# Two-layer transformer trunk: retention, mLSTM and squared-ReLU MLP phases

A Trainium2 kernel in Tile, and a series of changes to it. Each change is traced through the code, then its result is given.

The kernel keeps 256 tokens of width 2048 in `x_sb` and a transposed copy in `hT`, whose columns 0 to S hold float32r high parts and S to 2S low parts. Each phase appends steps to one list. Most steps run TensorE matmuls on weight chunks that were loaded into `raw` and split into `wh` and `wl`, and ScalarE and VectorE evacuate the PSUM tiles. `later(delay, fn)` places work a given number of steps ahead, so that attention and normalisation run between the weight blocks. Per-head results are transposed into `zT` and multiplied by `out_slice` and `out_last` into `yacc`, which is then added to `x_sb`. Tile orders engines by the recorded reads and writes, and a tag's `bufs` count bounds how many of its tiles are live at once.

## The inputs

The reference program's inputs, by name, type and shape:

~~~text
x: float32 [1, 256, 2048]
positions: int32 [1, 256]
norm_g: float32 [2, 4, 2048]
ret_w_in: float32 [1, 2048, 12288]
ret_w_out: float32 [1, 4096, 2048]
mlstm_w_in: float32 [1, 2048, 6160]
mlstm_b_gate: float32 [1, 16]
mlstm_norm_g: float32 [1, 2048]
mlstm_w_out: float32 [1, 2048, 2048]
mlp_w1: float32 [2, 2048, 8192]
mlp_w2: float32 [2, 8192, 2048]
~~~

## The kernel

This version passes the check below. Parts that the changes do not touch are left out, as marked.

~~~python
from contextlib import ExitStack
import numpy as np
import concourse.bass as bass
import concourse.tile as tile
from concourse import mybir
from concourse.masks import make_identity
from concourse._compat import with_exitstack
F32 = mybir.dt.float32
F32R = mybir.dt.float32r
BF16 = mybir.dt.bfloat16
I32 = mybir.dt.int32
AF = mybir.ActivationFunctionType
ALU = mybir.AluOpType
AX = mybir.AxisListType
PSUM = bass.MemoryType.PSUM
P = 128
D = 2048
KT = D // P
S = 256
EPS = 1e-6
MAGIC = 12582912.0
TWO_PI = float(np.float32(2.0 * np.pi))
HALF = float(np.float32(0.49999997))
KA = 2
KB = 2 * KA
UN = 4 // KA
CE = KA * 512
KG = 4 * KA
SPLIT = 9
RAW = 4
# ... lines 31 to 34 left out
NV = 11
NG = 3
PACE = 1.5
X0 = 9
XN = 1
WARM = 14
EARLY = 4
RH, RV = 8, 4096
MV, MG = 2048, 6144
# ... lines 44 to 52 left out
def trunk(ctx, tc, x, xt, positions, gcols, grows, w_rqk, w_rvg, w_ro, w_mqk, w_mvo, w_mg, b_gate,
          mg_cols, w_mo, w1a, w1b, w2, inv_freq, decay, out):
    nc = tc.nc
    const = ctx.enter_context(tc.tile_pool(name="const", bufs=1))
    wp = ctx.enter_context(tc.tile_pool(name="wp", bufs=SPLIT))
    work = ctx.enter_context(tc.tile_pool(name="work", bufs=1))
    small = ctx.enter_context(tc.tile_pool(name="small", bufs=3))
    dram = ctx.enter_context(tc.tile_pool(name="dram", bufs=1, space=bass.MemoryType.DRAM))
    psA = ctx.enter_context(tc.tile_pool(name="psA", bufs=4, space=PSUM))
    psB = ctx.enter_context(tc.tile_pool(name="psB", bufs=4, space=PSUM))
    gc_0 = const.tile([P, KT], F32, name="gc_0")
    nc.scalar.dma_start(out=gc_0, in_=gcols[:, 0:KT])
    gc_sb = const.tile([P, 2, 4, KT], F32, name="gc_sb")
    nc.gpsimd.dma_start(out=gc_sb.rearrange("p a b k -> p (a b k)"), in_=gcols)
    ident = const.tile([P, P], F32, name="ident")
    make_identity(nc, ident)
    neg_half = const.tile([P, 4], F32, name="neg_half")
    nc.gpsimd.memset(neg_half, -0.5)
    ones = const.tile([P, 2, 2, 2], F32, name="ones")
    nc.gpsimd.memset(ones, 1.0)
    x_sb = const.tile([P, 2, D], F32, name="x_sb")
    yacc = const.tile([P, 2, D], F32, name="yacc")
    hT_room = const.tile([P, 128 + KT * 2 * S], F32R, name="hT")
    hT = hT_room[:, 72:72 + KT * 2 * S].rearrange("p (k s) -> p k s", s=2 * S)
    rs = const.tile([P, 2, 2], F32, name="rs")
    rrow = const.tile([P, S], F32, name="rrow")
    xt_sb = [work.tile([P, KT // 2, S], F32, tag="zT", name="xt_sb", bufs=2) for _ in range(2)]
    def load_xt(k0, k1, queue):
        queue.dma_start(out=xt_sb[k0 // 8][:, k0 % 8:(k1 - 1) % 8 + 1, :], in_=xt[:, k0:k1, :])
    def load_x(t, nb):
        sl = slice(nb * 512, (nb + 1) * 512)
        nc.sync.dma_start(out=x_sb[:, t, sl], in_=x[t * P:(t + 1) * P, sl])
    mg_sb = const.tile([P, KT], F32, name="mg_sb")
    nc.gpsimd.dma_start(out=mg_sb, in_=mg_cols)
    bg_sb = const.tile([8, 2], F32, name="bg_sb")
# ... lines 88 to 91 left out
    def chunk(load):
        loads.append(load)
        return len(loads) - 1
    def step(fn, *ids):
        steps.append((ids, fn))
    now = [0]
    due = []
    def later(delay, fn):
        due.append((now[0] + delay, fn))
    def load_w(w):
        return lambda raw, queue: queue.dma_start(out=raw, in_=w)
    def mm_a(ps, xt, kt0, t, w, first, last, cols=slice(0, 512)):
        wh = w[0].rearrange("p (t c) -> p t c", c=512)
        wl = w[1].rearrange("p (t c) -> p t c", c=512)
        for i in range(KA):
# ... lines 107 to 110 left out
            nc.tensor.matmul(ps, xl, wh[:, i, cols], start=False, stop=last and i == KA - 1)
    def upper_b(ps, xt, kt0, wh, first, last):
        wh = wh.rearrange("p (t c) -> p t c", c=256)
        for i in range(KB):
            for j in range(2):
                nc.tensor.matmul(ps[j], wh[:, i, j * P:(j + 1) * P], xt[:, kt0 + i, :],
                                 start=first and i == 0, stop=last and i == KB - 1)
    def lower_b(ps, xt, kt0, wl):
        wl = wl.rearrange("p (t c) -> p t c", c=256)
        for i in range(KB):
            for j in range(2):
                nc.tensor.matmul(ps[j][:, 0:S], wl[:, i, j * P:(j + 1) * P], xt[:, kt0 + i, 0:S],
                                 start=False, stop=False)
    def halves(dst, ps):
        nc.scalar.copy(dst, ps[:, S:2 * S])
        nc.vector.tensor_tensor(dst, ps[:, 0:S], dst, op=ALU.add)
    def acc_tile():
        return psA.tile([P, 512], F32, tag="acc", name="acc")
    def block_a(w, evac, skew=False, before=None, tile=acc_tile):
        n = KT // KA
        ids = [chunk(load_w(w[c])) for c in range(n)]
        box = {}
        def part(t, c, ws):
            if c == 0:
                box[t] = tile()
            mm_a(box[t], hT, KA * c, t, ws[0], c == 0, c == n - 1)
        def opening(c, ws):
            wh, wl = (w.rearrange("p (t c) -> p t c", c=512) for w in ws[0])
            if c == 0:
                for t in range(2):
                    box[t] = tile()
            for low, w in ((0, wh), (S, wh), (0, wl)):
                for i in range(KA):
                    for t in range(2):
                        nc.tensor.matmul(box[t], hT[:, KA * c + i, low + t * P:low + (t + 1) * P], w[:, i],
                                         start=c + i + low == 0 and w is wh, stop=False)
        def upper(t, c, w):
            for i in range(KA):
                xh = hT[:, KA * c + i, t * P:(t + 1) * P]
                for low in range(2):
                    nc.tensor.matmul(box[t], xh, w[low][:, i * 512:(i + 1) * 512],
                                     start=c + i + low == 0, stop=False)
        def lower(t, c, w):
            for i in range(KA):
                nc.tensor.matmul(box[t], hT[:, KA * c + i, S + t * P:S + (t + 1) * P],
                                 w[0][:, i * 512:(i + 1) * 512], start=False, stop=False)
        if skew:
            for t in range(2):
                for c in range(n):
                    def go(ws, t=t, c=c):
                        if c == 0:
                            box[t] = tile()
                            upper(t, 0, ws[0])
                        elif c == 1:
                            upper(t, 1, ws[1])
                            lower(t, 0, ws[0])
                            lower(t, 1, ws[1])
                        else:
                            part(t, c, ws)
                        if c == n - 1:
                            evac(box[t], t)
                    step(go, *(ids[0:2] if c == 1 else [ids[c]]))
        else:
            for c in range(n):
                if before is not None:
                    step(lambda ws, c=c: before(c))
                def go(ws, c=c):
                    if c < EARLY and before is not None:
                        opening(c, ws)
                    else:
                        for t in range(2):
                            part(t, c, ws)
                    if c == n - 1:
                        for t in range(2):
                            evac(box[t], t)
                step(go, ids[c])
    def block_b(w, evac, between={}):
        n = KT // KB
        ids = [chunk(load_w(w[c])) for c in range(n)]
        box = []
        turns = (((0, 0),), ((0, 1), (1, 0)), ((1, 1), (1, 2), (1, 3)), ((0, 2), (0, 3)))
        for k, turn in enumerate(turns):
            used = sorted({c for _, c in turn})
            def go(ws, k=k, turn=turn, used=used):
                if not box:
                    box.extend([acc_tile(), acc_tile()])
                for low, c in turn:
                    w = ws[used.index(c)][low]
                    if low:
                        lower_b(box, hT, KB * c, w)
                    else:
                        upper_b(box, hT, KB * c, w, c == 0, c == n - 1)
                if k == len(turns) - 1:
                    evac(box)
            step(go, *[ids[c] for c in used])
            if k in between:
                step(lambda ws, f=between[k]: f())
    def out_slice(w, zt, first, between={}):
        for nb in range(4):
            box = {}
            for c in range(UN):
                i = chunk(load_w(w[nb, c]))
                def go(ws, nb=nb, c=c, box=box):
                    z = zt()
                    for t in range(2):
                        if c == 0:
                            box[t] = acc_tile()
                        mm_a(box[t], z, KA * c, t, ws[0], c == 0, c == UN - 1)
                    if c < UN - 1:
                        return
                    for t in range(2):
                        dst = yacc[:, t, nb * 512:(nb + 1) * 512]
                        if first:
                            nc.scalar.copy(dst, box[t])
                        else:
                            nc.vector.tensor_tensor(dst, box[t], dst, op=ALU.add)
                step(go, i)
                if UN * nb + c in between:
                    step(lambda ws, f=between[UN * nb + c]: f())
    def out_last(w, zt, layer, which, gcol, final):
        ids = [[chunk(load_w(w[nb, c])) for c in range(UN)] for nb in range(4)]
        state = {"ps": {}, "ss": {}}
        def finish(t, i, lo, hi):
            last = hi == D
            if last:
                pre = small.tile([P, 1], F32, tag="v", name="pre")
                nc.vector.tensor_reduce(pre, state["ss"][t][:, 0:i], axis=AX.X, op=ALU.add)
                nc.vector.tensor_scalar(pre, pre, 1.0 / D, EPS, op0=ALU.mult, op1=ALU.add)
            y = yacc[:, t, lo:hi]
            nc.vector.tensor_tensor(y, state["ps"][t][:, 0:hi - lo], y, op=ALU.add)
            g = state["rows"][lo // 1024][:, lo % 1024:(hi - 1) % 1024 + 1]
            ss = state["ss"][t][:, i:i + 1]
            if not last:
                later(1, lambda: (square_sum(y, ss),
                                  nc.gpsimd.tensor_tensor(y, y, g, op=ALU.mult)))
            else:
                square_sum(y, ss)
                m = small.tile([P, 1], F32, tag="m", name="m")
                nc.vector.scalar_tensor_tensor(m, ss, 1.0 / D, pre, op0=ALU.mult, op1=ALU.add)
                r = small.tile([P, 1], F32, tag="r", name="r")
                nc.gpsimd.tensor_tensor(r, m, neg_half[:, 0:1], op=ALU.pow)
                nc.vector.tensor_tensor(y, y, g, op=ALU.mult)
                residual(t, r, gcol, final)
        def piece(ts, i, lo, hi):
            nb, cols = lo // 512, slice(lo % 512, (hi - 1) % 512 + 1)
            for c in range(UN):
                def go(ws, c=c):
                    z = zt()
                    if lo == 0 and c == 0:
                        if 0 in ts:
                            load_rows(state, layer, which)
                        for t in ts:
                            state["ss"][t] = small.tile([P, 5], F32, tag="ss", name="ss")
                    for t in ts:
                        if c == 0:
                            state["ps"][t] = acc_tile()
                        mm_a(state["ps"][t][:, 0:hi - lo], z, KA * c, t, ws[0], c == 0, c == UN - 1, cols)
                    if c == UN - 1:
                        for t in ts:
                            finish(t, i, lo, hi)
# ... lines 271 to 278 left out
    def load_rows(state, layer, which):
        rows = []
        for i, tag in enumerate(("vh", "vb")):
            r = work.tile([P, 1032 if tag == "vh" else 1024], F32, tag=tag, name="rows")
# ... lines 283 to 286 left out
        state["rows"] = rows
    def split_scaled(src, r, h, l):
        nc.scalar.mul(h, src, r)
        nc.vector.scalar_tensor_tensor(l, src, r, h.bitcast(F32), op0=ALU.mult, op1=ALU.subtract)
    def weigh(ps, w, j):
        pt = work.tile([P, 384], F32, tag="rs", name="pt")
        nc.vector.tensor_tensor(pt, ps, w, op=ALU.mult)
        h = work.tile([P, 384], F32R, tag="s%d" % j, name="pth")
        l = work.tile([P, 384], F32R, tag="s%d" % (2 + j), name="ptl")
        nc.scalar.copy(h, pt)
        nc.vector.tensor_tensor(l, pt, h.bitcast(F32), op=ALU.subtract)
        return h, l
    def mm_pv(ps, pt, sl, vh, vl, first, last):
        nc.tensor.matmul(ps, pt[0][:, sl], vh, start=first, stop=False)
        nc.tensor.matmul(ps, pt[0][:, sl], vl, start=False, stop=False)
        nc.tensor.matmul(ps, pt[1][:, sl], vh, start=False, stop=last)
    def warm_up():
        a = small.tile([P, 1], F32, tag="v", name="warm")
        nc.vector.memset(a, 0.0)
        nc.scalar.mul(a, a, 1.0)
        b = work.tile([P, 512], BF16, tag="rc", name="idle")
        nc.vector.memset(b, 0.0)
        ps = psA.tile([P, 512], F32, tag="acc", name="idle_ps")
        for _ in range(WARM):
            nc.tensor.matmul(ps, b[:, 0:P], b, start=True, stop=True)
    def square_sum(src, acc):
        junk = work.tile([P, 512], BF16, tag="rc", name="junk")
        nc.scalar.activation(junk[:, 0:src.shape[-1]], src, AF.Square, accum_out=acc)
    def rstd_many(ss, n, k):
        m = small.tile([P, k], F32, tag="mm", name="mm")
        nc.vector.tensor_scalar(m, ss, 1.0 / n, EPS, op0=ALU.mult, op1=ALU.add)
        r = small.tile([P, k], F32, tag="rm", name="rm")
        nc.gpsimd.tensor_tensor(r, m, neg_half[:, 0:k], op=ALU.pow)
        return r
    def rstd_of(ss, n, parts=4, out=None):
        v = small.tile([P, 1], F32, tag="v", name="v")
# ... lines 323 to 325 left out
        m = small.tile([P, 1], F32, tag="m", name="m")
        nc.vector.tensor_scalar(m, ss, 1.0 / n, EPS, op0=ALU.mult, op1=ALU.add)
        if out is None:
            out = small.tile([P, 1], F32, tag="r", name="r")
        nc.gpsimd.tensor_tensor(out, m, neg_half[:, 0:1], op=ALU.pow)
        return out
    def residual(t, r, gcol, final):
        def add(nb):
            sl = slice(nb * 512, (nb + 1) * 512)
            if final and t and nb == 0:
                nc.scalar.mul(yacc[:, t, sl], yacc[:, t, sl], r)
                nc.gpsimd.tensor_tensor(x_sb[:, t, sl], yacc[:, t, sl], x_sb[:, t, sl], op=ALU.add)
            else:
                nc.vector.scalar_tensor_tensor(x_sb[:, t, sl], yacc[:, t, sl], r, x_sb[:, t, sl],
                                               op0=ALU.mult, op1=ALU.add)
        for nb in range(4):
            if final:
                add(nb)
            else:
                later(nb + t, lambda nb=nb: add(nb))
        if final:
            for i, nb in enumerate((1, 2, 3, 0)):
                sl = slice(nb * 512, (nb + 1) * 512)
                (nc.scalar if i % 2 else nc.sync).dma_start(out=out[t * P:(t + 1) * P, sl], in_=x_sb[:, t, sl])
        if not final:
            pre_norm(t, gcol, D1 if t else D0)
            if t == 0:
                held.update(range(now[0], now[0] + 5))
                slow.update(range(now[0] + 5, now[0] + 15))
    def pre_norm(t, gcol, delays):
        for nb in range(4):
            later(delays[nb], lambda nb=nb: turn_x(t, nb, gcol))
        later(delays[4], lambda: norm(t))
    def turn_x(t, nb, gcol):
        transpose_split(x_sb[:, t, nb * 512:(nb + 1) * 512], hT, 4 * nb, t, gcol)
    def norm(t):
        ss = small.tile([P, 4], F32, tag="ss2", name="ss2")
        for nb in range(4):
            later(nb, lambda nb=nb: square_sum(x_sb[:, t, nb * 512:(nb + 1) * 512], ss[:, nb:nb + 1]))
        def finish():
            rstd_of(ss, D, out=rs[:, t, 0:1])
            nc.gpsimd.tensor_scalar(rs[:, t, 1:2], rs[:, t, 0:1], 0.5, None, op0=ALU.mult)
        later(5, finish)
    def row_scale():
        ps = psB.tile([P, S], F32, tag="b", name="rr")
        for t in range(2):
            nc.tensor.matmul(ps[:, t * P:(t + 1) * P], rs[:, t, 0:1].broadcast_to([P, P]), ident,
                             start=True, stop=True)
        nc.scalar.copy(rrow, ps)
    def transpose_split(src, dst, kt0, t, gcol=None):
        ps = psB.tile([P, 4, P], F32, tag="b", name="tr")
        for i in range(4):
            nc.tensor.transpose(ps[:, i, :], src[:, i * P:(i + 1) * P], ident)
        hs = slice(t * P, (t + 1) * P)
        ls = slice(S + t * P, S + (t + 1) * P)
        if gcol is None:
            h = dst[:, kt0:kt0 + 4, hs]
            nc.scalar.copy(h, ps)
            nc.vector.tensor_tensor(dst[:, kt0:kt0 + 4, ls], ps, h.bitcast(F32), op=ALU.subtract)
        else:
            for i in range(4):
                nc.scalar.mul(dst[:, kt0 + i, hs], ps[:, i, :], gcol[:, kt0 + i:kt0 + i + 1])
            for i in range(4):
                h = dst[:, kt0 + i, hs]
                g = gcol[:, kt0 + i:kt0 + i + 1]
                nc.vector.scalar_tensor_tensor(dst[:, kt0 + i, ls], ps[:, i, :], g, h.bitcast(F32),
                                               op0=ALU.mult, op1=ALU.subtract)
    def z_tile():
        return work.tile([P, 4, 2 * S], F32R, tag="zT", name="zT", bufs=2)
    cos = const.tile([P, S], F32, name="cos")
    sin = const.tile([P, S], F32, name="sin")
    inv = small.tile([P, 1], F32, tag="inv", name="inv", bufs=1)
    nc.gpsimd.dma_start(out=inv, in_=inv_freq)
    pos_i = work.tile([P, S], I32, tag="z", name="pos_i", bufs=2)
    nc.gpsimd.dma_start(out=pos_i, in_=positions.partition_broadcast(P))
    def make_rotary():
        def tmp(nm):
            tag = {"ang": "s0", "al": "s2", "acc": "s3", "rnd": "q", "frac": "rs"}[nm]
            return work.tile([P, S], F32, tag=tag, name=nm)
        ang = tmp("ang")
        nc.vector.tensor_copy(ang, pos_i)
        nc.vector.tensor_scalar(ang, ang, inv, None, op0=ALU.mult)
        ahr = work.tile([P, S], F32R, tag="s1", name="ahr")
        nc.vector.tensor_copy(ahr, ang)
        ah = ahr.bitcast(F32)
        al = tmp("al")
        nc.vector.tensor_tensor(al, ang, ah, op=ALU.subtract)
        p = inv_two_pi_parts(5)
        acc = tmp("acc")
        rnd = tmp("rnd")
        nc.vector.tensor_scalar(acc, ah, p[4], None, op0=ALU.mult)
        for src, c in ((al, p[3]), (ah, p[3]), (al, p[2])):
            nc.vector.scalar_tensor_tensor(acc, src, c, acc, op0=ALU.mult, op1=ALU.add)
        frac = tmp("frac")
        def fold(src, c):
            nc.vector.tensor_scalar(rnd, src, c, MAGIC, op0=ALU.mult, op1=ALU.add)
            nc.vector.tensor_scalar(rnd, rnd, MAGIC, None, op0=ALU.subtract)
            nc.vector.scalar_tensor_tensor(frac, src, c, rnd, op0=ALU.mult, op1=ALU.subtract)
            nc.vector.tensor_tensor(acc, acc, frac, op=ALU.add)
        def angle(dst, shift):
            if shift:
                nc.vector.tensor_scalar(acc, acc, shift, None, op0=ALU.add)
            nc.vector.tensor_scalar(rnd, acc, MAGIC, None, op0=ALU.add)
            nc.vector.tensor_scalar(rnd, rnd, MAGIC, None, op0=ALU.subtract)
            nc.vector.tensor_tensor(frac, acc, rnd, op=ALU.subtract)
            nc.vector.tensor_scalar(frac, frac, HALF, -HALF, op0=ALU.min, op1=ALU.max)
            nc.scalar.activation(dst, frac, AF.Sin, scale=TWO_PI)
        for n, (src, c) in enumerate(((ah, p[2]), (al, p[1]), (ah, p[1]), (al, p[0]), (ah, p[0]))):
            later(2 + n, lambda src=src, c=c: fold(src, c))
        later(8, lambda: angle(sin, 0.0))
        later(9, lambda: angle(cos, 0.25))
        later(10, scale_rotary)
    def scale_rotary():
        row_scale()
        nc.vector.tensor_tensor(cos, cos, rrow, op=ALU.mult)
        nc.vector.tensor_tensor(sin, sin, rrow, op=ALU.mult)
    def spread(scores, values, turn, first, last):
        def go():
            values()
            later(4, lambda: turn(0))
            later(5 if last else 6, lambda: turn(1))
        return {0: scores, 2: go} if last else {2: scores, 5: go} if first else {1: scores, 3: go}
    def retention_phase(layer):
        live = [dict() for _ in range(RH)]
        def v_evac(h):
            def go(ps, t):
                if t == 0:
                    live[h]["vh"] = work.tile([P, 1032], F32R, tag="vh", name="vh")
                    live[h]["vl"] = work.tile([P, 1032], F32R, tag="vl", name="vl")
                sl = slice(t * 512, (t + 1) * 512)
                split_scaled(ps, rs[:, t, 0:1], live[h]["vh"][:, sl], live[h]["vl"][:, sl])
            return go
        def g_evac(h):
            def go(ps, t):
                if t == 0:
                    live[h]["g"] = work.tile([P, 1024], F32, tag="vb", name="g")
                nc.scalar.activation(live[h]["g"][:, t * 512:(t + 1) * 512], ps, AF.Silu,
                                     scale=rs[:, t, 0:1])
            return go
        def qk_evac(h, nm, scale):
            def go(ps):
                a = work.tile([P, 2, S], F32, tag="rc", name="rc")
                b = work.tile([P, 2, S], F32, tag="rs", name="rs")
                r = work.tile([P, 2, S], F32, tag=nm, name=nm)
                for j in range(2):
                    halves(r[:, j], ps[j])
                    for dst, f in ((a, cos), (b, sin)):
                        if scale == 1.0:
                            nc.vector.tensor_tensor(dst[:, j], r[:, j], f, op=ALU.mult)
                        else:
                            nc.vector.scalar_tensor_tensor(dst[:, j], r[:, j], scale, f,
                                                           op0=ALU.mult, op1=ALU.mult)
                nc.gpsimd.tensor_tensor(r[:, 0, :], a[:, 0, :], b[:, 1, :], op=ALU.subtract)
                nc.gpsimd.tensor_tensor(r[:, 1, :], a[:, 1, :], b[:, 0, :], op=ALU.add)
                live[h][nm] = r
                if nm == "q":
                    dc = work.tile([P, 384], F32, tag="w", name="dc", bufs=2)
                    nc.gpsimd.dma_start(out=dc, in_=decay[h])
                    live[h]["dc"] = dc
            return go
        def attn(h, last=False):
            L = live[h]
            def scores():
                ps = psB.tile([P, 384], F32, tag="b", name="sc")
# ... lines 490 to 494 left out
            def values():
                mv = small.tile([P, 2, 2], F32, tag="mv", name="mv")
                pv = []
                for t in range(2):
                    ps = psB.tile([P, 512], F32, tag="b", name="pv")
                    pairs = ((0, 0),) if t == 0 else ((128, 0), (256, 1))
                    for i, (c, m) in enumerate(pairs):
                        sl = slice(m * 512, (m + 1) * 512)
                        mm_pv(ps, L["pt"], slice(c, c + P), L["vh"][:, sl], L["vl"][:, sl],
                              i == 0, i == len(pairs) - 1)
                    pv.append(ps)
                for t in range(2):
                    st = small.tile([P, 6], F32, tag="st", name="st")
                    nc.vector.bn_stats(st, pv[t])
                    nc.vector.bn_aggr(mv[:, t, :], st)
                r = rstd_many(mv[:, :, 1], 1.0, 2)
                def scale():
                    L["z"] = []
                    for t in range(2):
                        z = work.tile([P, 512], F32, tag="z", name="z", bufs=2)
                        nc.vector.tensor_scalar(z, pv[t], mv[:, t, 0:1], r[:, t:t + 1],
                                                op0=ALU.subtract, op1=ALU.mult)
                        nc.vector.tensor_tensor(z, z, L["g"][:, t * 512:(t + 1) * 512], op=ALU.mult)
                        L["z"].append(z)
                later(1, scale)
            def turn(t):
                if t == 0:
                    L["zT"] = z_tile()
                transpose_split(L["z"][t], L["zT"], 0, t)
            return spread(scores, values, turn, h == 0, last)
        def in_v(h):
            block_a(w_rvg[h], v_evac(h))
        def in_g(h):
            block_a(w_rvg[RH + h], g_evac(h))
        def in_qk(h, between={}):
            block_b(w_rqk[h], qk_evac(h, "q", 1.0), between)
            block_b(w_rqk[RH + h], qk_evac(h, "k", 0.0625), {k - 4: f for k, f in between.items()})
        v_evac0, g_evac0 = v_evac(0), g_evac(0)
        def start(c):
            for low in range(2):
                for kt in (2 * c, 2 * c + 1):
                    src = xt_sb[kt // 8][:, kt % 8, :]
                    g = gc_0[:, kt:kt + 1]
                    if low:
                        nc.vector.scalar_tensor_tensor(hT[:, kt, S:2 * S], src, g, hT[:, kt, 0:S].bitcast(F32),
                                                       op0=ALU.mult, op1=ALU.subtract)
                    elif c < EARLY:
                        nc.vector.tensor_scalar(hT[:, kt, 0:S], src, g, None, op0=ALU.mult)
                    else:
                        nc.scalar.mul(hT[:, kt, 0:S], src, g)
            if c == 0:
                later(N0, lambda: norm(0))
                later(N1, lambda: norm(1))
        block_a(w_rvg[0], lambda ps, t: later(NV, lambda: v_evac0(ps, t)), before=start,
                tile=lambda: psB.tile([P, 512], F32, tag="b", name="acc0"))
        step(lambda ws: make_rotary())
        block_a(w_rvg[RH], lambda ps, t: later(NG, lambda: g_evac0(ps, t)))
        in_qk(0)
        for h in range(1, RH):
# ... lines 554 to 556 left out
            if h < RH - 1:
                out_slice(w_ro[h - 1], lambda h=h: live[h - 1]["zT"], h == 1)
        out_slice(w_ro[RH - 2], lambda: live[RH - 2]["zT"], False, attn(RH - 1, True))
        out_last(w_ro[RH - 1], lambda: live[RH - 1]["zT"], layer, 1,
                 gc_sb[:, layer, 2, :], False)
    def mlstm_phase(layer):
        G = 4
        live = [dict() for _ in range(G)]
        gt = {}
        def gates():
            n = KT // KG
            box = []
            for c in range(n):
                def go(ws, c=c):
                    if c == 0:
                        box.append(acc_tile())
                    wh = ws[0][0].rearrange("p (t c) -> p t c", c=P)
                    for i in range(KG):
                        nc.tensor.matmul(box[0], wh[:, i], hT[:, KG * c + i, :], start=c + i == 0,
                                         stop=c == n - 1 and i == KG - 1)
                    if c == n - 1:
                        gate_math(box[0])
                if c == n - 1:
                    step(lambda ws: row_scale())
                i = chunk(load_w(w_mg[c]))
                packed_ids.add(i)
                step(go, i)
        def gate_math(ps):
            tags = {"e": "s0", "u": "s1", "d": "s2", "ln": "s3", "ig": "rc", "fg": "rs", "M": "s1",
                    "bc": "s2", "a": "s0", "mo": "s3", "ab": "rs"}
            def t8(nm):
                return work.tile([P, S], F32, tag=tags[nm], name=nm)[0:8]
            one8 = work.tile([P, P], F32, tag="z", name="one8", bufs=2)[0:8]
            nc.gpsimd.memset(one8, 1.0)
            b15 = small.tile([8, 2], F32, tag="b15", name="b15", bufs=1)
            nc.vector.tensor_scalar(b15, bg_sb, 1.0 / 15.0, None, op0=ALU.mult)
            ig, fg = t8("ig"), t8("fg")
            raw = work.tile([P, S], F32, tag="s0", name="graw")
            low = work.tile([P, S], F32, tag="s1", name="glow")
# ... lines 596 to 623 left out
            mn = small.tile([8, 1], F32, tag="mn", name="mn", bufs=1)
# ... lines 625 to 628 left out
            Md = dram.tile([8, S], F32, name="Md")
            nc.gpsimd.dma_start(out=Md, in_=M)
            gt.update(a=a, ab=ab, Md=Md, mo=mo)
        def gate_cols():
            ps = psB.tile([P, 5, 8], F32, tag="b", name="gc")
# ... lines 634 to 636 left out
            ac = const.tile([P, 3, 8], F32, name="ac")
            en = const.tile([P, 2, 8], F32, name="en")
# ... lines 639 to 642 left out
        def v_evac(g):
            def go(ps, t):
                if t == 0:
                    for nm, one in (("vh", 1.0), ("vl", 0.0)):
                        v = work.tile([P, 1032], F32R, tag=nm, name=nm)
                        live[g][nm] = v.rearrange("p (t h c) -> p t h c", t=2, h=2)
                        nc.gpsimd.tensor_scalar(live[g][nm][:, :, :, 256:258], ones, one, None,
                                                op0=ALU.mult)
                split_scaled(ps.rearrange("p (h c) -> p h c", h=2), rs[:, t, 0:1],
                             live[g]["vh"][:, t, :, 0:256], live[g]["vl"][:, t, :, 0:256])
            return go
        def o_evac(g):
            def go(ps, t):
                if t == 0:
                    live[g]["o"] = work.tile([P, 1024], F32, tag="vb", name="o")
                o = live[g]["o"][:, t * 512:(t + 1) * 512]
                nc.scalar.activation(o, ps, AF.Tanh, scale=rs[:, t, 1:2])
                nc.gpsimd.tensor_scalar(o, o, 0.5, 0.5, op0=ALU.mult, op1=ALU.add)
            return go
        def qk_evac(g, nm, scale):
            def go(ps):
                r = work.tile([P, 2, S], F32, tag=nm, name=nm)
                for j in range(2):
                    halves(r[:, j], ps[j])
                    if scale is None:
                        nc.vector.tensor_tensor(r[:, j], r[:, j], rrow, op=ALU.mult)
                    else:
                        nc.vector.scalar_tensor_tensor(r[:, j], r[:, j], scale, rrow,
                                                       op0=ALU.mult, op1=ALU.mult)
                live[g][nm] = r
            return go
        def attn(g):
            L = live[g]
            def load_m():
                L["w"] = []
                for j in range(2):
                    h = 2 * g + j
                    w = work.tile([P, 384], F32, tag="w", name="w", bufs=2)
                    m = gt["Md"][h:h + 1, :]
                    nc.gpsimd.dma_start(out=w[:, 0:S], in_=m.partition_broadcast(P))
                    nc.gpsimd.dma_start(out=w[:, S:384], in_=m[:, P:S].partition_broadcast(P))
                    L["w"].append(w)
            def weights():
                for j in range(2):
# ... lines 687 to 695 left out
            def scores():
                weights()
                L["pt"] = []
                for j in range(2):
                    ps = psB.tile([P, 384], F32, tag="b", name="sc")
                    for m, n0, n1, c0 in ((0, 0, 256, 0), (1, 128, 256, 256)):
                        nc.tensor.matmul(ps[:, c0:c0 + n1 - n0], L["k"][:, j, m * P:(m + 1) * P],
                                         L["q"][:, j, n0:n1], start=True, stop=True)
                    L["pt"].append(weigh(ps, L["w"][j], j))
            def values():
                pv = []
                for t in range(2):
                    for j in range(2):
                        ps = psB.tile([P, 512], F32, tag="b", name="pv")
                        pairs = ((0, 0),) if t == 0 else ((128, 0), (256, 1))
                        for i, (c, m) in enumerate(pairs):
                            mm_pv(ps[:, 0:258], L["pt"][j], slice(c, c + P), L["vh"][:, m, j, :],
                                  L["vl"][:, m, j, :], i == 0, i == len(pairs) - 1)
                        pv.append(ps)
                d = small.tile([P, 4], F32, tag="d", name="d")
                for i, ps in enumerate(pv):
                    t, h = i // 2, 2 * g + i % 2
                    di = d[:, i:i + 1]
                    nc.vector.tensor_scalar(di, ps[:, 256:257], -1.0, gt["en"][:, t, h:h + 1],
                                            op0=ALU.mult, op1=ALU.max)
                    nc.vector.tensor_tensor(di, ps[:, 256:257], di, op=ALU.max)
                nc.vector.reciprocal(d, d)
                ss = small.tile([P, 4], F32, tag="ssh", name="ssh")
                for i, ps in enumerate(pv):
                    junk = work.tile([P, 512], BF16, tag="rc", name="junk")
                    nc.scalar.activation(junk[:, 0:256], ps[:, 0:256], AF.Square, scale=d[:, i:i + 1],
                                         accum_out=ss[:, i:i + 1])
                def scale():
                    r = rstd_many(ss, 256.0, 4)
                    nc.gpsimd.tensor_tensor(r, r, d, op=ALU.mult)
                    def finish():
                        L["z"] = []
                        for t in range(2):
                            z = work.tile([P, 512], F32, tag="z", name="z", bufs=2)
                            for j in range(2):
                                i = 2 * t + j
                                o = L["o"][:, t * 512 + j * 256:t * 512 + (j + 1) * 256]
                                nc.vector.scalar_tensor_tensor(z[:, j * 256:(j + 1) * 256],
                                                               pv[i][:, 0:256], r[:, i:i + 1], o,
                                                               op0=ALU.mult, op1=ALU.mult)
                            L["z"].append(z)
                    later(1, finish)
                later(1, scale)
            def turn(t):
                if t == 0:
                    L["zT"] = z_tile()
                transpose_split(L["z"][t], L["zT"], 0, t, mg_sb[:, 4 * g:4 * g + 4])
            def values_next():
                values()
                if g + 1 < G:
                    live[g + 1]["load_m"]()
            L["load_m"] = load_m
            return spread(scores, values_next, turn, g == 0, g == G - 1)
        def in_v(g, skew=False):
            block_a(w_mvo[g], v_evac(g), skew)
        def in_o(g):
            block_a(w_mvo[4 + g], o_evac(g))
        def in_qk(g, between={}):
            block_b(w_mqk[g], qk_evac(g, "q", None), between)
            block_b(w_mqk[4 + g], qk_evac(g, "k", float(np.float32(128.0 ** -0.5))),
                    {k - 4: f for k, f in between.items()})
        parts = [attn(g) for g in range(G)]
        in_v(0, skew=True)
        gates()
# ... lines 765 to 767 left out
        for g in range(1, G):
            in_qk(g, parts[g - 1])
            in_v(g)
            in_o(g)
            if g < G - 1:
                out_slice(w_mo[g - 1], lambda g=g: live[g - 1]["zT"], g == 1)
        out_slice(w_mo[G - 2], lambda: live[G - 2]["zT"], False, parts[G - 1])
        out_last(w_mo[G - 1], lambda: live[G - 1]["zT"], layer, 1,
                 gc_sb[:, layer, 2, :], False)
    def mlp_phase(layer, final):
        NS = 16
        a, b = w1b[layer], w2[layer]
        mids = [None] * NS
        first = {}
        def evac_rows(ps, t):
            r = work.tile([P, 512], F32, tag="z", name="r", bufs=2)
            nc.scalar.activation(r, ps, AF.Relu, scale=rs[:, t, 0:1])
            nc.vector.tensor_tensor(r, r, r, op=ALU.mult)
            first[t] = r
        def turn():
            mids[0] = z_tile()
            for t in range(2):
                transpose_split(first[t], mids[0], 0, t)
        def evac_cols(s, half):
            def go(ps):
                if half == 0:
                    mids[s] = z_tile()
                r = work.tile([P, 2, S], F32, tag="rc", name="r")
                for j in range(2):
                    halves(r[:, j], ps[j])
                    nc.vector.scalar_tensor_tensor(r[:, j], r[:, j], 0.0, rrow, op0=ALU.max, op1=ALU.mult)
                r2 = work.tile([P, 2, S], F32, tag="rs", name="r2")
                nc.gpsimd.tensor_tensor(r2, r, r, op=ALU.mult)
                h = mids[s][:, 2 * half:2 * half + 2, 0:S]
                nc.scalar.square(h, r)
                nc.vector.tensor_tensor(mids[s][:, 2 * half:2 * half + 2, S:2 * S], r2, h.bitcast(F32),
                                        op=ALU.subtract)
            return go
        def in_slice(s, between={}):
            for half in range(2):
                block_b(a[2 * (s - 1) + half], evac_cols(s, half),
                        {k - 4 * half: f for k, f in between.items()})
        block_a(w1a[layer], evac_rows, skew=True)
        in_slice(1, {1: row_scale, 3: turn})
        for s in range(2, NS):
            out_slice(b[s - 2], lambda s=s: mids[s - 2], s == 2)
            in_slice(s)
        out_slice(b[NS - 2], lambda: mids[NS - 2], False)
        nxt = None if final else gc_sb[:, layer + 1, 0, :]
        out_last(b[NS - 1], lambda: mids[NS - 1], layer, 3, nxt, final)
    retention_phase(0)
    mlp_phase(0, False)
    mlstm_phase(1)
    mlp_phase(1, True)
    def pace(n):
        return n // 2 + (n > 0) if n < 16 else int(8 + (n - 15) * PACE)
    last_use = {}
    for n, (ids, _) in enumerate(steps):
# ... lines 826 to 830 left out
    def load_to(end, queue=nc.sync):
        for i in range(loaded[0], min(end, len(loads))):
            before = {1: (2, 4), 2: (4, 6), 3: (6, 8), 4: (8, 12), 6: (12, 16)}
            if i in before and i < 4:
                load_xt(*before[i], nc.sync if i == 1 else queue)
            for k in range(XN * (i - X0), XN * (i - X0 + 1)):
                if 0 <= k < 8:
                    load_x(k // 4, k % 4)
            tiles[i] = wp.tile([P, CE], F32, tag="raw", name="raw", bufs=RAW)
            if i == 0:
                nc.sync.dma_start(out=tiles[i][:, 0:512], in_=w_rvg[0, 0, :, 0:512])
                load_xt(0, 2, nc.scalar)
                nc.sync.dma_start(out=tiles[i][:, 512:CE], in_=w_rvg[0, 0, :, 512:CE])
            else:
                loads[i](tiles[i], queue)
# ... lines 846 to 852 left out
    for n, (ids, fn) in enumerate(steps):
# ... lines 854 to 858 left out
        def split_next(now):
# ... lines 860 to 863 left out
            wh = wp.tile([P, CE], F32R, tag="wh", name="wh")
            for part in (slice(0, 512), slice(512, CE)) if split < EARLY else (slice(0, CE),):
                nc.scalar.copy(wh[:, part], raw[:, part])
                if split == 0:
                    load_to(loaded[0] + 1, nc.scalar)
            packed = split in packed_ids
            wl = wh if packed else wp.tile([P, CE], F32R, tag="wl", name="wl")
            tiles[split] = (wh, wl)
            def low_packed():
                h, r = (t.rearrange("p (t c) -> p t c", c=P) for t in (wh, raw))
                nc.vector.tensor_tensor(h[:, :, 64:104], r[:, :, 0:40], h[:, :, 0:40].bitcast(F32),
                                        op=ALU.subtract)
            def low(early=split < EARLY):
                h = wh.bitcast(F32)
                for part in (slice(0, 512), slice(512, CE)) if early else (slice(0, CE),):
                    nc.vector.tensor_tensor(wl[:, part], raw[:, part], h[:, part], op=ALU.subtract)
# ... lines 880 to 886 left out
        def split_to(end, now):
            nonlocal many
            while split < min(gone + SPLIT, pace(n), end) and (many > 0 or split <= soon):
                many -= 1
                split_next(now)
# ... lines 892 to 906 left out
def columns_a(w):
    k, n = w.shape
    return np.ascontiguousarray(w.reshape(k // (KA * P), KA, P, n // 512, 512).transpose(3, 0, 2, 1, 4)).reshape(
        n // 512, k // (KA * P), P, CE)
def columns_b(w):
    k, n = w.shape
    return np.ascontiguousarray(w.reshape(k // (KB * P), KB, P, n // 256, 256).transpose(3, 0, 2, 1, 4)).reshape(
        n // 256, k // (KB * P), P, CE)
def rows_a(w):
    k, n = w.shape
    return np.ascontiguousarray(w.reshape(k // 512, UN, KA, P, n // 512, 512).transpose(0, 4, 1, 3, 2, 5)).reshape(
        k // 512, n // 512, UN, P, CE)
def gate_columns(w):
    out = np.zeros((KT // KG, P, KG, P), w.dtype)
    rows = w.reshape(KT // KG, KG, P, 16).transpose(0, 2, 1, 3)
    out[..., 0:8], out[..., 32:40] = rows[..., 0:8], rows[..., 8:16]
    return out.reshape(KT // KG, P, CE)
def kernel(**inputs):
# ... lines 925 to 952 left out
    args = [nc.dram_tensor(k, v.shape, mybir.dt.from_np(v.dtype), kind="ExternalInput").ap()
            for k, v in arrays.items()]
    out = nc.dram_tensor("out", (S, D), F32, kind="ExternalOutput").ap()
# ... lines 956 to 960 left out
~~~

## The check

Each version is built for the chip and then run in the instruction-level simulator with its race detector on. The run must end, and the outputs must be finite and agree with the reference within bounds. A version can fail by a data race (a PSUM bank conflict among them), a semaphore race, a deadlock, NaN or inf, wrong values, a read of memory that it has not written, or a refusal by the build. The simulator fills memory that was never written with NaN and refuses most reads of bytes that still belong to an earlier tile. Tile gives a tile its slot at its first write; tiles of one tag take their slots in the order in which the code first writes them, while other ready work may be reordered; a deadlock over slots is found when the kernel is built.

## Change 1, to the kernel above

~~~diff
--- before.py
+++ after.py
@@ -390,6 +390,35 @@
                 g = gcol[:, kt0 + i:kt0 + i + 1]
                 nc.vector.scalar_tensor_tensor(dst[:, kt0 + i, ls], ps[:, i, :], g, h.bitcast(F32),
                                                op0=ALU.mult, op1=ALU.subtract)
+    def turn_blocks(src, dst, kt0, t, gcol=None):
+        b = work.tile([P, 512], F32, tag="z", name="zb", bufs=2)
+        nc.vector.transpose(b.rearrange("p (m k c) -> p k m c", m=4, c=32),
+                            src.rearrange("p (k m c) -> p k m c", m=4, c=32))
+        def away():
+            d = dram.tile([P, 512], F32, tag="zd", name="zd", bufs=2)
+            nc.sync.dma_start(out=d, in_=b)
+            later(2, lambda: back(d.rearrange("(i a) (m f) -> m a i f", i=4, m=4)))
+        def back(d):
+            q = work.tile([P, 512], F32, tag="z", name="zq", bufs=2)
+            for m in range(4):
+                nc.sync.dma_start(out=q[32 * m:32 * m + 32].rearrange("a (i f) -> a i f", i=4), in_=d[m])
+            later(2, lambda: parts(q.rearrange("p (i k c) -> p k i c", k=4, c=32)))
+        def parts(q):
+            def part(k, lo):
+                return dst[:, k, lo + t * P:lo + t * P + P].rearrange("p (i c) -> p i c", c=32)
+            for i in range(4):
+                if gcol is None:
+                    nc.scalar.copy(part(kt0 + i, 0), q[:, i])
+                else:
+                    nc.scalar.mul(part(kt0 + i, 0), q[:, i], gcol[:, i:i + 1])
+            for i in range(4):
+                h = part(kt0 + i, 0).bitcast(F32)
+                if gcol is None:
+                    nc.vector.tensor_tensor(part(kt0 + i, S), q[:, i], h, op=ALU.subtract)
+                else:
+                    nc.vector.scalar_tensor_tensor(part(kt0 + i, S), q[:, i], gcol[:, i:i + 1], h,
+                                                   op0=ALU.mult, op1=ALU.subtract)
+        later(1, away)
     def z_tile():
         return work.tile([P, 4, 2 * S], F32R, tag="zT", name="zT", bufs=2)
     cos = const.tile([P, S], F32, name="cos")
@@ -443,7 +472,7 @@
         def go():
             values()
             later(4, lambda: turn(0))
-            later(5 if last else 6, lambda: turn(1))
+            later(5 if last else 8, lambda: turn(1))
         return {0: scores, 2: go} if last else {2: scores, 5: go} if first else {1: scores, 3: go}
     def retention_phase(layer):
         live = [dict() for _ in range(RH)]
@@ -514,13 +543,14 @@
                         z = work.tile([P, 512], F32, tag="z", name="z", bufs=2)
                         nc.vector.tensor_scalar(z, pv[t], mv[:, t, 0:1], r[:, t:t + 1],
                                                 op0=ALU.subtract, op1=ALU.mult)
-                        nc.vector.tensor_tensor(z, z, L["g"][:, t * 512:(t + 1) * 512], op=ALU.mult)
-                        L["z"].append(z)
+                        g = L["g"][:, t * 512:(t + 1) * 512]
+                        nc.vector.tensor_tensor(g, z, g, op=ALU.mult)
+                        L["z"].append(g)
                 later(1, scale)
             def turn(t):
                 if t == 0:
                     L["zT"] = z_tile()
-                transpose_split(L["z"][t], L["zT"], 0, t)
+                (transpose_split if last else turn_blocks)(L["z"][t], L["zT"], 0, t)
             return spread(scores, values, turn, h == 0, last)
         def in_v(h):
             block_a(w_rvg[h], v_evac(h))
@@ -731,20 +761,19 @@
                     def finish():
                         L["z"] = []
                         for t in range(2):
-                            z = work.tile([P, 512], F32, tag="z", name="z", bufs=2)
                             for j in range(2):
                                 i = 2 * t + j
                                 o = L["o"][:, t * 512 + j * 256:t * 512 + (j + 1) * 256]
-                                nc.vector.scalar_tensor_tensor(z[:, j * 256:(j + 1) * 256],
-                                                               pv[i][:, 0:256], r[:, i:i + 1], o,
+                                nc.vector.scalar_tensor_tensor(o, pv[i][:, 0:256], r[:, i:i + 1], o,
                                                                op0=ALU.mult, op1=ALU.mult)
-                            L["z"].append(z)
+                            L["z"].append(L["o"][:, t * 512:(t + 1) * 512])
                     later(1, finish)
                 later(1, scale)
             def turn(t):
                 if t == 0:
                     L["zT"] = z_tile()
-                transpose_split(L["z"][t], L["zT"], 0, t, mg_sb[:, 4 * g:4 * g + 4])
+                (transpose_split if g == G - 1 else turn_blocks)(L["z"][t], L["zT"], 0, t,
+                                                                 mg_sb[:, 4 * g:4 * g + 4])
             def values_next():
                 values()
                 if g + 1 < G:
@@ -780,14 +809,14 @@
         mids = [None] * NS
         first = {}
         def evac_rows(ps, t):
-            r = work.tile([P, 512], F32, tag="z", name="r", bufs=2)
+            r = work.tile([P, 512], F32, tag="qk"[t], name="r")
             nc.scalar.activation(r, ps, AF.Relu, scale=rs[:, t, 0:1])
             nc.vector.tensor_tensor(r, r, r, op=ALU.mult)
             first[t] = r
-        def turn():
-            mids[0] = z_tile()
-            for t in range(2):
-                transpose_split(first[t], mids[0], 0, t)
+        def turn(t):
+            if t == 0:
+                mids[0] = z_tile()
+            turn_blocks(first[t], mids[0], 0, t)
         def evac_cols(s, half):
             def go(ps):
                 if half == 0:
@@ -808,7 +837,7 @@
                 block_b(a[2 * (s - 1) + half], evac_cols(s, half),
                         {k - 4 * half: f for k, f in between.items()})
         block_a(w1a[layer], evac_rows, skew=True)
-        in_slice(1, {1: row_scale, 3: turn})
+        in_slice(1, {1: row_scale, 3: lambda: turn(0), 7: lambda: turn(1)})
         for s in range(2, NS):
             out_slice(b[s - 2], lambda s=s: mids[s - 2], s == 2)
             in_slice(s)
~~~

The change replaces TensorE transposes in the retention, mLSTM and MLP phases with `turn_blocks`, a 32×32 block transpose on VectorE followed by a round trip through DRAM, and moves their sources out of tag `"z"`. Two things are to be checked: whether the `zb` and `zq` tiles can share the two slots of tag `"z"`, and whether `parts` fills both halves of `mids[0]` before `out_slice` reads it.

In retention, `nc.vector.tensor_tensor(g, z, g, op=ALU.mult)` is the last reader of both `z` tiles, so they are free before the first `zb`. In the MLP the sources lie in tags `"q"` and `"k"`. Let `turn(0)` run at step M: `zb` is written at M and `zq` at M+3. `turn(1)` writes its `zb` at M+5 and its `zq` at M+8. The first `zb` is last read by the DMA at M+1 and the first `zq` by `parts` at M+5, so two slots are enough.

Key 3 fires after the first `block_b` of `in_slice(1)`, and key 7 becomes key 3 of the second, four turns on, so `turn(1)` is step M+5. Its delays of 1, 2 and 2 put `parts` for t=1 at M+10.

`out_slice(b[s - 2], ...)` with s=2 starts at M+6, and that step calls `mm_a` for t=0 and t=1. `parts` for t=0 has already given `mids[0]` a slot, but the t=1 columns have no writer ahead of these matmuls. Tile has nothing to wait for, and TensorE reads bytes still belonging to an earlier `zT`.

Verdict: it reads memory that it has not written, or goes out of bounds.

Result: the version read memory that it had not written, or went out of bounds.

~~~text
RuntimeError: Attempt to read data for sbuf tensor zT_6696 (id: 1108) accessed memory that's potentially conflicting with
  - zT_6040 (line 423, id: 1006)
~~~

## Change 2, to the kernel above

This one passes the check and is taken as given; a later change starts from it.

~~~diff
--- before.py
+++ after.py
@@ -390,6 +390,35 @@
                 g = gcol[:, kt0 + i:kt0 + i + 1]
                 nc.vector.scalar_tensor_tensor(dst[:, kt0 + i, ls], ps[:, i, :], g, h.bitcast(F32),
                                                op0=ALU.mult, op1=ALU.subtract)
+    def turn_blocks(src, dst, kt0, t, gcol=None):
+        b = work.tile([P, 512], F32, tag="z", name="zb", bufs=2)
+        nc.vector.transpose(b.rearrange("p (m k c) -> p k m c", m=4, c=32),
+                            src.rearrange("p (k m c) -> p k m c", m=4, c=32))
+        def away():
+            d = dram.tile([P, 512], F32, tag="zd", name="zd", bufs=2)
+            nc.sync.dma_start(out=d, in_=b)
+            later(2, lambda: back(d.rearrange("(i a) (m f) -> m a i f", i=4, m=4)))
+        def back(d):
+            q = work.tile([P, 512], F32, tag="z", name="zq", bufs=2)
+            for m in range(4):
+                nc.sync.dma_start(out=q[32 * m:32 * m + 32].rearrange("a (i f) -> a i f", i=4), in_=d[m])
+            later(2, lambda: parts(q.rearrange("p (i k c) -> p k i c", k=4, c=32)))
+        def parts(q):
+            def part(k, lo):
+                return dst[:, k, lo + t * P:lo + t * P + P].rearrange("p (i c) -> p i c", c=32)
+            for i in range(4):
+                if gcol is None:
+                    nc.scalar.copy(part(kt0 + i, 0), q[:, i])
+                else:
+                    nc.scalar.mul(part(kt0 + i, 0), q[:, i], gcol[:, i:i + 1])
+            for i in range(4):
+                h = part(kt0 + i, 0).bitcast(F32)
+                if gcol is None:
+                    nc.vector.tensor_tensor(part(kt0 + i, S), q[:, i], h, op=ALU.subtract)
+                else:
+                    nc.vector.scalar_tensor_tensor(part(kt0 + i, S), q[:, i], gcol[:, i:i + 1], h,
+                                                   op0=ALU.mult, op1=ALU.subtract)
+        later(1, away)
     def z_tile():
         return work.tile([P, 4, 2 * S], F32R, tag="zT", name="zT", bufs=2)
     cos = const.tile([P, S], F32, name="cos")
~~~

## Change 3, on top of change 2

~~~diff
--- before.py
+++ after.py
@@ -472,7 +472,7 @@
         def go():
             values()
             later(4, lambda: turn(0))
-            later(5 if last else 6, lambda: turn(1))
+            later(5 if last else 8, lambda: turn(1))
         return {0: scores, 2: go} if last else {2: scores, 5: go} if first else {1: scores, 3: go}
     def retention_phase(layer):
         live = [dict() for _ in range(RH)]
@@ -543,13 +543,14 @@
                         z = work.tile([P, 512], F32, tag="z", name="z", bufs=2)
                         nc.vector.tensor_scalar(z, pv[t], mv[:, t, 0:1], r[:, t:t + 1],
                                                 op0=ALU.subtract, op1=ALU.mult)
-                        nc.vector.tensor_tensor(z, z, L["g"][:, t * 512:(t + 1) * 512], op=ALU.mult)
-                        L["z"].append(z)
+                        g = L["g"][:, t * 512:(t + 1) * 512]
+                        nc.vector.tensor_tensor(g, z, g, op=ALU.mult)
+                        L["z"].append(g)
                 later(1, scale)
             def turn(t):
                 if t == 0:
                     L["zT"] = z_tile()
-                transpose_split(L["z"][t], L["zT"], 0, t)
+                (transpose_split if last else turn_blocks)(L["z"][t], L["zT"], 0, t)
             return spread(scores, values, turn, h == 0, last)
         def in_v(h):
             block_a(w_rvg[h], v_evac(h))
@@ -760,14 +761,12 @@
                     def finish():
                         L["z"] = []
                         for t in range(2):
-                            z = work.tile([P, 512], F32, tag="z", name="z", bufs=2)
                             for j in range(2):
                                 i = 2 * t + j
                                 o = L["o"][:, t * 512 + j * 256:t * 512 + (j + 1) * 256]
-                                nc.vector.scalar_tensor_tensor(z[:, j * 256:(j + 1) * 256],
-                                                               pv[i][:, 0:256], r[:, i:i + 1], o,
+                                nc.vector.scalar_tensor_tensor(o, pv[i][:, 0:256], r[:, i:i + 1], o,
                                                                op0=ALU.mult, op1=ALU.mult)
-                            L["z"].append(z)
+                            L["z"].append(L["o"][:, t * 512:(t + 1) * 512])
                     later(1, finish)
                 later(1, scale)
             def turn(t):
~~~

The change sends all retention heads but the last through `turn_blocks`, and writes the gated results of retention and mLSTM into `L["g"]` and `L["o"]` in place. Two things are to be checked: whether each tag `"vb"` tile stays valid until its last transpose has read it, and whether `zb` and `zq` obtain slots of tag `"z"` in time for `parts` to fill `zT` before `out_slice`.

`L["z"]` now holds halves of the one `"vb"` tile. With `values` at step N, the product is written at N+1 in retention and N+2 in mLSTM, and the transposes run at N+4 and N+8. The hook sits in `in_qk` with two or four turns left. The next `"vb"` write is an evacuation in the eighth step of a `block_a` behind it, so N+10 or later. For the last head or group, `out_slice` has five steps left after `go`; the transposes run at N+4 and N+5, and `load_rows` takes `"vb"` from N+6 on. Each tile stays valid.

In retention, `nc.vector.tensor_tensor(g, z, g, op=ALU.mult)` ends both `z` tiles at N+1. `zb` and `zq` are then written at N+4, N+7, N+8 and N+11. The DMA at N+5 ends the first `zb` and `parts` at N+9 the first `zq`, so two slots serve. `parts` for t=1 runs at N+13. Tags `"vh"` and `"vb"` have one slot each, so `in_v(h)` and `in_g(h)`, eight steps each, follow the hook, and `out_slice` starts no earlier than N+19.

Verdict: it passes the check.

Result: the version passed the check.

## Change 4, on top of change 3

~~~diff
--- before.py
+++ after.py
@@ -772,7 +772,8 @@
             def turn(t):
                 if t == 0:
                     L["zT"] = z_tile()
-                transpose_split(L["z"][t], L["zT"], 0, t, mg_sb[:, 4 * g:4 * g + 4])
+                (transpose_split if g == G - 1 else turn_blocks)(L["z"][t], L["zT"], 0, t,
+                                                                 mg_sb[:, 4 * g:4 * g + 4])
             def values_next():
                 values()
                 if g + 1 < G:
~~~

The change sends the mLSTM groups other than the last through `turn_blocks`, passing the same slice of `mg_sb`, in place of `transpose_split`. Two things are to be checked: whether `parts` pairs each column of `gcol` with the right feature chunk and fills `zT` before `out_slice` reads it, and whether `zb` and `zq` find free slots of tag `"z"` while the source stays in `L["o"]`.

`nc.vector.transpose` swaps token and feature inside each 32×32 block, and the DRAM view `m a i f` moves the feature block m into the partition. Partition 32m+a of `q[:, i]` therefore holds feature 32m+a of chunk i for all 128 tokens. `gcol[:, i:i + 1]`, cut from `mg_sb[:, 4 * g:4 * g + 4]`, is the column of that chunk, as kt0 is 0. With `values` at step N, `parts` runs at N+9 and N+13. Two or four turns of `in_qk`, then eight steps each of `in_v` and `in_o`, come before `out_slice`, which starts at N+19 or later. The `zT` tile is full by then.

`finish` writes into `o` and requests no tile of tag `"z"`. The two `zb` are written at N+4 and N+8, the two `zq` at N+7 and N+11. The DMA at N+5 returns the first slot and `parts` at N+9 the second, so at most two tiles are live. `L["o"]` is read at N+4 and N+8; the next `"vb"` write is `o_evac` in the last step of `in_o`, at N+18 or later. The last group uses `transpose_split` and takes no slot of `"z"`.

Verdict: it passes the check.

Result: the version passed the check.

## Change 5, on top of change 3

~~~diff
--- before.py
+++ after.py
@@ -404,20 +404,17 @@
                 nc.sync.dma_start(out=q[32 * m:32 * m + 32].rearrange("a (i f) -> a i f", i=4), in_=d[m])
             later(2, lambda: parts(q.rearrange("p (i k c) -> p k i c", k=4, c=32)))
         def parts(q):
-            def part(k, lo):
-                return dst[:, k, lo + t * P:lo + t * P + P].rearrange("p (i c) -> p i c", c=32)
+            def part(k0, k1, lo):
+                return dst[:, kt0 + k0:kt0 + k1, lo + t * P:lo + t * P + P].rearrange("p k (i c) -> p k i c", c=32)
+            if gcol is None:
+                nc.scalar.copy(part(0, 4, 0), q)
+                nc.vector.tensor_tensor(part(0, 4, S), q, part(0, 4, 0).bitcast(F32), op=ALU.subtract)
+                return
             for i in range(4):
-                if gcol is None:
-                    nc.scalar.copy(part(kt0 + i, 0), q[:, i])
-                else:
-                    nc.scalar.mul(part(kt0 + i, 0), q[:, i], gcol[:, i:i + 1])
+                nc.scalar.mul(part(i, i + 1, 0), q[:, i:i + 1], gcol[:, i:i + 1])
             for i in range(4):
-                h = part(kt0 + i, 0).bitcast(F32)
-                if gcol is None:
-                    nc.vector.tensor_tensor(part(kt0 + i, S), q[:, i], h, op=ALU.subtract)
-                else:
-                    nc.vector.scalar_tensor_tensor(part(kt0 + i, S), q[:, i], gcol[:, i:i + 1], h,
-                                                   op0=ALU.mult, op1=ALU.subtract)
+                nc.vector.scalar_tensor_tensor(part(i, i + 1, S), q[:, i:i + 1], gcol[:, i:i + 1],
+                                               part(i, i + 1, 0).bitcast(F32), op0=ALU.mult, op1=ALU.subtract)
         later(1, away)
     def z_tile():
         return work.tile([P, 4, 2 * S], F32R, tag="zT", name="zT", bufs=2)
@@ -543,9 +540,8 @@
                         z = work.tile([P, 512], F32, tag="z", name="z", bufs=2)
                         nc.vector.tensor_scalar(z, pv[t], mv[:, t, 0:1], r[:, t:t + 1],
                                                 op0=ALU.subtract, op1=ALU.mult)
-                        g = L["g"][:, t * 512:(t + 1) * 512]
-                        nc.vector.tensor_tensor(g, z, g, op=ALU.mult)
-                        L["z"].append(g)
+                        nc.vector.tensor_tensor(z, z, L["g"][:, t * 512:(t + 1) * 512], op=ALU.mult)
+                        L["z"].append(z)
                 later(1, scale)
             def turn(t):
                 if t == 0:
@@ -772,7 +768,8 @@
             def turn(t):
                 if t == 0:
                     L["zT"] = z_tile()
-                transpose_split(L["z"][t], L["zT"], 0, t, mg_sb[:, 4 * g:4 * g + 4])
+                (transpose_split if g == G - 1 else turn_blocks)(L["z"][t], L["zT"], 0, t,
+                                                                 mg_sb[:, 4 * g:4 * g + 4])
             def values_next():
                 values()
                 if g + 1 < G:
~~~

The change merges the copies and subtractions in `parts` into wider instructions, returns the gated retention result to its `z` tile, and sends most mLSTM groups through `turn_blocks`. Two things are to be checked: whether the merged `part` views and `q` walk their elements in the same order, and whether `zb` can obtain a slot of tag `"z"` while both retention `z` tiles await their transposes.

`part(0, 4, lo)` cuts `dst` to four chunks of 128 columns and splits them with `"p k (i c) -> p k i c"` into [128, 4, 4, 32]. `q` arrives as `p k i c` with the same four extents, so copy and subtraction walk k, i, c alike. With `gcol`, `part(i, i + 1, lo)` and `q[:, i:i + 1]` are both [128, 1, 4, 32]. The merged views match.

With `values` at step N, `scale` at N+1 writes one `z` tile per t, both in tag `"z"` with `bufs=2`, and `L["z"].append(z)` keeps both as transpose sources. `turn(0)` is due at N+4 and `turn(1)` at N+8. For every head but the last, `turn(0)` calls `turn_blocks`, whose `nc.vector.transpose` is the first write of `zb` and the last read of the first `z`.

That transpose needs a slot with 0 of 2 free. The first `z` gives its slot back only after this same transpose. The second `z` waits for the transpose of `turn(1)`, which writes the second `zb`, and that tile stands behind the first in the tag's order. Nothing can move, and the circle closes at head 0.

Verdict: it deadlocks.

Result: the version deadlocked.

~~~text
DeadlockException: Deadlock detected!
Tile zb_1106 (needed by I-1107, InstStreamTranspose from kernel.py::395) is waiting for a slot of tag 'z' of pool 'work' (bufs=2); all of that tag's slots are held by z_1026, z_1029.
If the tiles on a line above must be live at the same time, raise bufs= for their tag or give some of them another tag.
  line 981, in kernel: with tile.TileContext(nc) as tc:
~~~

## Change 6, on top of change 3

~~~diff
--- before.py
+++ after.py
@@ -394,14 +394,12 @@
         b = work.tile([P, 512], F32, tag="z", name="zb", bufs=2)
         nc.vector.transpose(b.rearrange("p (m k c) -> p k m c", m=4, c=32),
                             src.rearrange("p (k m c) -> p k m c", m=4, c=32))
-        def away():
-            d = dram.tile([P, 512], F32, tag="zd", name="zd", bufs=2)
-            nc.sync.dma_start(out=d, in_=b)
-            later(2, lambda: back(d.rearrange("(i a) (m f) -> m a i f", i=4, m=4)))
-        def back(d):
+        def place():
             q = work.tile([P, 512], F32, tag="z", name="zq", bufs=2)
-            for m in range(4):
-                nc.sync.dma_start(out=q[32 * m:32 * m + 32].rearrange("a (i f) -> a i f", i=4), in_=d[m])
+            for i in range(4):
+                cols = slice(P * i, P * i + P)
+                nc.sync.dma_start(out=q[:, cols].rearrange("(m a) f -> a m f", a=32),
+                                  in_=b[32 * i:32 * i + 32].rearrange("a (m f) -> a m f", m=4))
             later(2, lambda: parts(q.rearrange("p (i k c) -> p k i c", k=4, c=32)))
         def parts(q):
             def part(k, lo):
@@ -418,7 +416,7 @@
                 else:
                     nc.vector.scalar_tensor_tensor(part(kt0 + i, S), q[:, i], gcol[:, i:i + 1], h,
                                                    op0=ALU.mult, op1=ALU.subtract)
-        later(1, away)
+        later(1, place)
     def z_tile():
         return work.tile([P, 4, 2 * S], F32R, tag="zT", name="zT", bufs=2)
     cos = const.tile([P, S], F32, name="cos")
@@ -472,7 +470,7 @@
         def go():
             values()
             later(4, lambda: turn(0))
-            later(5 if last else 8, lambda: turn(1))
+            later(5 if last else 6, lambda: turn(1))
         return {0: scores, 2: go} if last else {2: scores, 5: go} if first else {1: scores, 3: go}
     def retention_phase(layer):
         live = [dict() for _ in range(RH)]
@@ -772,7 +770,8 @@
             def turn(t):
                 if t == 0:
                     L["zT"] = z_tile()
-                transpose_split(L["z"][t], L["zT"], 0, t, mg_sb[:, 4 * g:4 * g + 4])
+                (transpose_split if g == G - 1 else turn_blocks)(L["z"][t], L["zT"], 0, t,
+                                                                 mg_sb[:, 4 * g:4 * g + 4])
             def values_next():
                 values()
                 if g + 1 < G:
@@ -808,14 +807,14 @@
         mids = [None] * NS
         first = {}
         def evac_rows(ps, t):
-            r = work.tile([P, 512], F32, tag="z", name="r", bufs=2)
+            r = work.tile([P, 512], F32, tag="qk"[t], name="r")
             nc.scalar.activation(r, ps, AF.Relu, scale=rs[:, t, 0:1])
             nc.vector.tensor_tensor(r, r, r, op=ALU.mult)
             first[t] = r
         def turn():
             mids[0] = z_tile()
             for t in range(2):
-                transpose_split(first[t], mids[0], 0, t)
+                turn_blocks(first[t], mids[0], 0, t)
         def evac_cols(s, half):
             def go(ps):
                 if half == 0:
~~~

The change replaces the DRAM round trip in `turn_blocks` with SBUF-to-SBUF DMAs, restores the shorter delay in `spread`, and uses the helper in mLSTM and the MLP too. Two things are to be checked: whether the MLP's `zb` and `zq` tiles can all obtain slots of tag `"z"`, and whether the rearranged view of `q` in `place` addresses the intended partitions.

The MLP's `r` tiles now lie in tags `"q"` and `"k"`, so tag `"z"` is free when `turn` runs. `turn` calls `turn_blocks` for t=0 and t=1 in one step, and each call writes a `zb`: 2 of 2 slots are taken. Both `place` calls are due one step later. The first DMA of `place` for t=0 is the first write of its `zq` and needs a third slot. The first `zb` is freed only after the four DMAs of this same `place`. The second `zb` is freed by the DMAs of the other `place`, which write a `zq` that comes behind the first in the tag's order. The circle is closed. In retention the turns are two steps apart, and the first `zb` has been read before the second is written.

The view `q[:, cols].rearrange("(m a) f -> a m f", a=32)` has a as dim 0, and its m steps 32 partitions. The Trainium skill, in "DMA: Bandwidth & Descriptors", says the partition comes from dim 0 only and later steps run inside the row. By that page this second fault would misplace data, but the deadlock stops the build before any DMA runs.

Verdict: it deadlocks.

Result: the version deadlocked.

~~~text
DeadlockException: Deadlock detected!
Tile zq_6695 (needed by I-6696, InstDMACopy from kernel.py::401) is waiting for a slot of tag 'z' of pool 'work' (bufs=2); all of that tag's slots are held by zb_6669, zb_6671.
If the tiles on a line above must be live at the same time, raise bufs= for their tag or give some of them another tag.
  line 983, in kernel: with tile.TileContext(nc) as tc:
~~~

## Change 7, on top of change 3

~~~diff
--- before.py
+++ after.py
@@ -404,20 +404,17 @@
                 nc.sync.dma_start(out=q[32 * m:32 * m + 32].rearrange("a (i f) -> a i f", i=4), in_=d[m])
             later(2, lambda: parts(q.rearrange("p (i k c) -> p k i c", k=4, c=32)))
         def parts(q):
-            def part(k, lo):
-                return dst[:, k, lo + t * P:lo + t * P + P].rearrange("p (i c) -> p i c", c=32)
+            def part(k0, k1, lo):
+                return dst[:, kt0 + k0:kt0 + k1, lo + t * P:lo + t * P + P].rearrange("p k (i c) -> p k i c", c=32)
+            if gcol is None:
+                nc.scalar.copy(part(0, 4, 0), q)
+                nc.vector.tensor_tensor(part(0, 4, S), q, part(0, 4, 0).bitcast(F32), op=ALU.subtract)
+                return
             for i in range(4):
-                if gcol is None:
-                    nc.scalar.copy(part(kt0 + i, 0), q[:, i])
-                else:
-                    nc.scalar.mul(part(kt0 + i, 0), q[:, i], gcol[:, i:i + 1])
+                nc.scalar.mul(part(i, i + 1, 0), q[:, i:i + 1], gcol[:, i:i + 1])
             for i in range(4):
-                h = part(kt0 + i, 0).bitcast(F32)
-                if gcol is None:
-                    nc.vector.tensor_tensor(part(kt0 + i, S), q[:, i], h, op=ALU.subtract)
-                else:
-                    nc.vector.scalar_tensor_tensor(part(kt0 + i, S), q[:, i], gcol[:, i:i + 1], h,
-                                                   op0=ALU.mult, op1=ALU.subtract)
+                nc.vector.scalar_tensor_tensor(part(i, i + 1, S), q[:, i:i + 1], gcol[:, i:i + 1],
+                                               part(i, i + 1, 0).bitcast(F32), op0=ALU.mult, op1=ALU.subtract)
         later(1, away)
     def z_tile():
         return work.tile([P, 4, 2 * S], F32R, tag="zT", name="zT", bufs=2)
@@ -761,6 +758,7 @@
                     def finish():
                         L["z"] = []
                         for t in range(2):
+                            z = work.tile([P, 512], F32, tag="z", name="z", bufs=2)
                             for j in range(2):
                                 i = 2 * t + j
                                 o = L["o"][:, t * 512 + j * 256:t * 512 + (j + 1) * 256]
@@ -772,7 +770,8 @@
             def turn(t):
                 if t == 0:
                     L["zT"] = z_tile()
-                transpose_split(L["z"][t], L["zT"], 0, t, mg_sb[:, 4 * g:4 * g + 4])
+                (transpose_split if g == G - 1 else turn_blocks)(L["z"][t], L["zT"], 0, t,
+                                                                 mg_sb[:, 4 * g:4 * g + 4])
             def values_next():
                 values()
                 if g + 1 < G:
~~~

The change merges the copies and subtractions in `parts` into wider instructions, adds a `z` tile request in the mLSTM `finish`, and sends all mLSTM groups but the last through `turn_blocks`. Two things are to be checked: whether that `z` request leaves the slots of tag `"z"` available to `zb` and `zq`, and whether the merged `part` views match `q` element for element.

`finish` asks for `z` by `work.tile([P, 512], F32, tag="z", name="z", bufs=2)`, but no instruction writes it. `nc.vector.scalar_tensor_tensor(o, ...)` still has `o` as its output, and `L["z"]` receives slices of `L["o"]`. A tile gets its slot at its first write, so this request takes 0 of the 2 slots. With `values` at step N, `zb` and `zq` are written at N+4, N+7, N+8 and N+11. The DMA at N+5 ends the first `zb`, and `parts` at N+9 ends the first `zq`, so at most two are live. `L["o"]` is last read at N+8, ahead of the next `o_evac` at N+18 or later, and `parts` for t=1 runs at N+13, ahead of `out_slice` at N+19 or later. In retention the product still goes to `g`, which ends both `z` tiles at N+1.

`part(0, 4, lo)` is `dst` cut to four chunks of 128 columns and split into [128, 4, 4, 32] in the order k, i, c. `q` is `p k i c` with the same extents, so one copy and one subtraction cover what the four of each did. With `gcol`, `part(i, i + 1, lo)`, `q[:, i:i + 1]` and `gcol[:, i:i + 1]` all name chunk i. The subtraction reads `part(0, 4, 0)` or `part(i, i + 1, 0)`, which Tile orders behind its ScalarE write.

Verdict: it passes the check.

Result: the version passed the check.

## Change 8, on top of change 3

~~~diff
--- before.py
+++ after.py
@@ -772,7 +772,8 @@
             def turn(t):
                 if t == 0:
                     L["zT"] = z_tile()
-                transpose_split(L["z"][t], L["zT"], 0, t, mg_sb[:, 4 * g:4 * g + 4])
+                (transpose_split if g == G - 1 else turn_blocks)(L["z"][t], L["zT"], 0, t,
+                                                                 mg_sb[:, 4 * g:4 * g + 4])
             def values_next():
                 values()
                 if g + 1 < G:
@@ -815,7 +816,7 @@
         def turn():
             mids[0] = z_tile()
             for t in range(2):
-                transpose_split(first[t], mids[0], 0, t)
+                turn_blocks(first[t], mids[0], 0, t)
         def evac_cols(s, half):
             def go(ps):
                 if half == 0:
~~~

The change replaces `transpose_split` with `turn_blocks` for the mLSTM groups other than the last and for both row halves of the MLP's first slice. Two things are to be checked: whether `zb` can obtain a slot of tag `"z"` while the MLP's two `r` tiles await their transposes, and whether `parts` completes `mids[0]` before `out_slice` reads it.

`evac_rows` writes one `r` per row half in tag `"z"` with `bufs=2`, and `first[t] = r` keeps both for `turn`. When `turn` runs, at step M, 2 of 2 slots are held. Its first `turn_blocks` call requests `zb`, whose first write is `nc.vector.transpose`, reading `first[0]`. That instruction needs a slot. The `r` of t=0 is released only once this transpose has read it. The `r` of t=1 is released by the transpose of the second call, which writes the second `zb`, and tag order puts that tile behind the first. The circle has no exit. Retention escapes it because its sources lie in `g`; the MLP of layer 0 follows and stops here.

For `mids[0]`, both chains have delays of 1, 2 and 2, so `parts` is due at M+5 for either half. The second half of `in_slice(1)` takes M+1 to M+4, and the first step of `out_slice` is M+5 too, so no step lies between write and read. The build does not get that far: `zb` already has no slot at M.

Verdict: it deadlocks.

Result: the version deadlocked.

~~~text
DeadlockException: Deadlock detected!
Tile zb_6697 (needed by I-6698, InstStreamTranspose from kernel.py::395) is waiting for a slot of tag 'z' of pool 'work' (bufs=2); all of that tag's slots are held by r_6458, r_6587.
Tile raw_6707 (needed by I-6708, InstDMACopy from kernel.py::102) is waiting for a slot of tag 'raw' (without tag= or offset=, a tile's tag is its name) of pool 'wp' (bufs=4); all of that tag's slots are held by raw_6606, raw_6632, raw_6690, raw_6701.
If the tiles on a line above must be live at the same time, raise bufs= for their tag or give some of them another tag.
  line 985, in kernel: with tile.TileContext(nc) as tc:
~~~
